# A change to a kernel

A Trainium2 kernel in Tile. Each change is traced through the code before it is run; then its result is given, and at the end why.

## The inputs

From the reference program:

~~~python
D_MODEL = 1024
BATCH = 1
SEQ = 256
DEPTH = 2
DEC_BATCH = 8
DEC_SEQ = 4
PAST_LEN = 2048
PAGE_SIZE = 128
N_EVEN = (DEPTH + 1) // 2
N_ODD = DEPTH // 2
N_SUB = 3
EPS = 1e-6
A_HEADS = 8
A_KV_HEADS = 2
A_HEAD_DIM = 64
A_GROUP = A_HEADS // A_KV_HEADS
WINDOW = 128
ROPE_THETA = 500000.0
ROT_DIM = A_HEAD_DIM // 4
B_WIDTH = D_MODEL // 2
B_BLOCKS = 8
B_BLOCK_DIM = B_WIDTH // B_BLOCKS
CONV_W = 4
RG_C = 8.0
C_HEADS = 8
C_KEY_DIM = D_MODEL // C_HEADS
C_VAL_DIM = D_MODEL // C_HEADS
C_CHUNK = 32
D_FF = ((8 * D_MODEL // 3 + 127) // 128) * 128
A_Q = A_HEADS * A_HEAD_DIM
A_KV = A_KV_HEADS * A_HEAD_DIM
EVEN_IN = A_Q + 2 * A_KV + 2 * B_WIDTH
EVEN_MIX = A_Q + B_WIDTH
C_HK = C_HEADS * C_KEY_DIM
ODD_MIX = C_HEADS * C_VAL_DIM
ODD_IN = 2 * C_HK + 2 * ODD_MIX
kernel_name = 'hybrid_swa_rglru_hgrn2_macaron_step'
~~~

The reference program's inputs, by name, type and shape:

~~~text
x_prompt: float32 [1, 256, 1024]
x_sample: float32 [8, 4, 1024]
c_prompt: float32 [1, 1024]
c_sample: float32 [8, 1024]
cache_k_win: float32 [1, 8, 128, 2, 64]
cache_v_win: float32 [1, 8, 128, 2, 64]
state_conv_rglru: float32 [1, 8, 3, 512]
state_h_rglru: float32 [1, 8, 512]
state_s_hgrn: float32 [1, 8, 8, 128, 128]
norm_pre: float32 [2, 3, 1024]
norm_post: float32 [2, 3, 1024]
ada_w: float32 [2, 3, 1024, 3072]
ada_b: float32 [2, 3, 3072]
ffn1_w_in: float32 [2, 1024, 5632]
ffn1_w_out: float32 [2, 2816, 1024]
ffn2_w_in: float32 [2, 1024, 5632]
ffn2_w_out: float32 [2, 2816, 1024]
even_w_in: float32 [1, 1024, 1792]
even_w_out: float32 [1, 1024, 1024]
attn_sinks: float32 [1, 8]
rg_conv_w: float32 [1, 4, 512]
rg_conv_b: float32 [1, 512]
rg_wa: float32 [1, 8, 64, 64]
rg_ba: float32 [1, 512]
rg_wx: float32 [1, 8, 64, 64]
rg_bx: float32 [1, 512]
rg_lambda: float32 [1, 512]
odd_w_in: float32 [1, 1024, 4096]
odd_w_out: float32 [1, 1024, 1024]
hgrn_lb_logits: float32 [2, 1024]
hgrn_gnorm: float32 [1, 128]
~~~

## The kernel

This version passes the check below. Parts that the changes do not touch are left out, as marked.

~~~python
from contextlib import ExitStack
import numpy as np
import concourse.bass as bass
import concourse.tile as tile
from concourse import mybir
from concourse._compat import with_exitstack
F32 = mybir.dt.float32
F32R = mybir.dt.float32r
I32 = mybir.dt.int32
AF = mybir.ActivationFunctionType
OP = mybir.AluOpType
AX = mybir.AxisListType
D = 1024
NT = 288
NPR = 256
NSQ = 8
TS = 4
NB = 8
FB = 22
SW = 7
PW = 316
CW = 312
X0 = 259
EPS = 1e-6
NEG = -1e30
NSUB = 6
RAW, HL, AW = 2, 5, 3
OUTER, KO = 4, 8
EV = 7.0
CV = (0.5, 1.5)
WARM = (22, 1, 4)
GAP = 0.2
KEEP = 1.5
MARG = 0.1
GAPS = (0.4, 0.3, 2.0, 0.2, 0.3)
SPARE, REST = 5, 3
NCH, NC0 = 12, 8
SPAN = (231, 95, 86, 278, 102, 285)
N_SMALL = 144 + 48 + 48 + 16 + 16 + 8 + 2 + 16 + 1 + 9 + 18
NG = NT // 4
@with_exitstack
def tile_trunk(ctx: ExitStack, tc: tile.TileContext, I: dict, O: dict):
    nc = tc.nc
    SY = nc.sync
    clk = {"t": 0.0, "dma": 0.0, "step": 0.0}
# ... lines 46 to 49 left out
    def ready(*aps):
        t = 0.0
        for ap in aps:
            t = max(t, (ap if isinstance(ap, float) else avail.get(ap.tensor.name, 0.0)) + 0.12)
        return t
    def place(e, r, c):
        q = held[e]
        while q and q[0][1] < clk["t"]:
            q.pop(0)
        i = 0
        while i < len(q) and q[i][0] < r + c:
            r = max(r, q[i][1])
            i += 1
        q.insert(i, (r, r + c))
        return r + c
    def cost(e, name, n, ins, out, kw):
        if e == "V":
            return 0.07 + n / 960
        if e == "G":
            return 0.15 + n / 475
        src = bass.MemoryType.PSUM in str(ins[0].space) if ins else False
        return (0.05 if src else 0.092) + n / 1200
    class Timed:
        def __init__(self, e, key):
            self.e, self.key = e, key
        def __getattr__(self, name):
            f = getattr(self.e, name)
            if "dma" in name:
                return f
            def call(*args, **kw):
                r = f(*args, **kw)
                self.note(name, args, kw)
                return r
            return call
        def note(self, name, args, kw):
# ... lines 85 to 88 left out
            if k == "P":
                n = out.free_size()
                start = max([clk["t"]] + [avail.get(v.tensor.name, 0.0) + 0.12 for v in ins])
                if name == "transpose":
                    c = 0.11
                elif "float32r" in str(ins[0].dtype):
                    c = n / 2400 + 0.003
                elif kw["lhsT"].free_size() <= 32:
                    c = max(n / 2400, 0.02) + 0.04
                elif n <= 64 and kw["lhsT"].free_size() == 64:
                    c = 0.085
                else:
# ... lines 101 to 108 left out
            for o in (out, kw.get("accum_out")):
                if o is not None and o.tensor.name not in parts:
                    avail[o.tensor.name] = max(end, avail.get(o.tensor.name, 0.0)) if o.tensor.name in shared else end
            clk["step"] = max(clk["step"], end)
    V, A, G, T = Timed(nc.vector, "V"), Timed(nc.scalar, "A"), Timed(nc.gpsimd, "G"), Timed(nc.tensor, "P")
    cp = ctx.enter_context(tc.tile_pool(name="cp", bufs=1))
    mp = ctx.enter_context(tc.tile_pool(name="mp", bufs=3))
    wp = ctx.enter_context(tc.tile_pool(name="wp", bufs=3))
    bp = ctx.enter_context(tc.tile_pool(name="bp", bufs=27))
    tp = ctx.enter_context(tc.tile_pool(name="tp", bufs=8))
    sp = ctx.enter_context(tc.tile_pool(name="sp", bufs=4))
    ps = ctx.enter_context(tc.tile_pool(name="ps", bufs=4, space=bass.MemoryType.PSUM))
    def flat(name, dt=F32):
        return bp.tile([128, 2 * PW], dt, tag="b", name=name)
    def dbl(name, dt=F32, w=NT):
        return flat(name, dt).rearrange("p (c t) -> p c t", c=2)[:, :, :w]
    def tmp(name, w=NT):
        return tp.tile([128, PW], F32, tag="t", name=name)[:, :w]
    def small(name, shape, tag=None, bufs=None):
        return sp.tile(shape, F32, tag=tag or "s%d" % int(np.prod(shape[1:])), name=name, bufs=bufs)
    def aux_ps(name):
        return ps.tile([128, 512], F32, tag="ps", name=name, bufs=8)
    cT = cp.tile([128, NB, 32], F32, name="cT")
    sm = cp.tile([128, N_SMALL], F32, name="sm")
    x = cp.tile([128, NB, NT], F32, name="x")
    for b in range(0, NB, 4):
        SY.dma_start(x[:, b:b + 4, :], I["xT"][:, b * NT:(b + 4) * NT].rearrange("p (b t) -> p b t", b=4))
        if b == 0:
            SY.dma_start(cT, I["cT"].rearrange("p (k m) -> p k m", k=NB))
    SY.dma_start(sm, I["small"])
    at = 0
    def take(n):
        nonlocal at
        at += n
        return sm[:, at - n:at]
    adab = take(144)
    gpre = take(48)
    gpost = take(48)
    cw = take(16)
    cb, ba, bx, lam = take(4), take(4), take(4), take(4)
    sinkp = take(8)
# ... lines 150 to 154 left out
    ident = cp.tile([128, 128], F32, name="ident")
    G.dma_start(ident, I["ident"])
    pick = cp.tile([128, 4, 128], F32, name="pick")
    mean1 = cp.tile([128, 32], F32, name="mean1")
    mean2 = cp.tile([128, 32], F32, name="mean2")
    rot = cp.tile([128, 128], F32, name="rot")
    smask2 = cp.tile([32, 2, 16], I32, name="smask2")
    ones = cp.tile([128, 128], F32, name="ones")
    V.memset(ones, 1.0)
    V.memset(mean1, 1.0 / D)
    V.memset(mean2, 2.0 / D)
    G.memset(pick, 0.0)
    for j in range(4):
        G.memset(pick[32 * j:32 * j + 1, j, :], 1.0)
    def warm(n):
        p = aux_ps("warm")[:, :128] if n else None
        for _ in range(n):
            T.matmul(p, lhsT=ones, rhs=ones, start=True, stop=True)
    warm(WARM[0])
    eps = cp.tile([128, 1], F32, name="eps")
    V.memset(eps, EPS)
    gph = cp.tile([128, 48], F32, name="gph")
    for i in range(NSUB):
        V.tensor_scalar(out=gph[:, 8 * i:8 * i + 8], in0=gpost[:, 8 * i:8 * i + 8],
                        scalar1=1.0 if i % 3 == 1 else 0.5, scalar2=None, op0=OP.mult)
    last_table = [None]
    NOSYNC = mybir.DependencyInfo(mybir.DependencyClass.NoSync, mybir.DependencyReason.DATA)
    def act(out, in_, f, **kw):
        r = A.activation(out, in_, f, **kw)
        if last_table[0] is not None:
            tc.add_manual_dep(r.ins, last_table[0], NOSYNC, reason="activation table order")
        last_table[0] = r.ins.name
        return r
    def after(r, prior):
        tc.add_manual_dep(r.ins, prior.ins.name, NOSYNC, reason="order")
        return r
    class Chain:
        def __init__(self, e):
            self.e, self.key, self.last = e, e.key, None
        def __getattr__(self, name):
            def call(*args, **kw):
                r = getattr(self.e, name)(*args, **kw)
                return self.add(r)
            return call
        def add(self, r):
            if self.last is not None:
                after(r, self.last)
            self.last = r
            return r
    sc = cT
    act(sc, cT, AF.Silu)
    sides = []
    def dma_eta(nbytes, free=0.0):
        clk["dma"] = max(clk["dma"], clk["t"] + 1.2, free + 1.2) + nbytes / 0.36e6
        return clk["dma"] + 1.0
    def side(gen, *aps):
        sides.append([max(clk["t"], ready(*aps)), gen])
    def run_sides():
        moved = True
        while moved:
            moved = False
            for e in list(sides):
                if e[0] <= clk["t"]:
                    clk["step"] = clk["t"]
                    r = next(e[1], False)
                    if r is False:
                        sides.remove(e)
                    elif r is None:
                        e[0] = clk["step"] + 0.12
                    elif isinstance(r, float):
                        e[0] = clk["t"] + r
                    else:
                        e[0] = ready(*r) + MARG
                    moved = True
                    break
    def until(*aps, gap=GAP, step=None):
        while ready(*aps) > clk["t"] + gap and (step or ada_ready()):
            if ada_ready():
                (step or ada_next)()
                run_sides()
            elif ready(*aps) > clk["t"] + KEEP:
                warm(1)
            else:
                break
    def drive(main):
        for _ in main:
            run_sides()
            split_some(1)
            ada_pace()
    def drain():
        while sides:
            run_sides()
            if sides:
                fill(min(e[0] for e in sides))
    def fill(t):
        while clk["t"] + GAP < t and ada_ready():
            ada_next()
        clk["t"] = max(clk["t"], t)
# ... lines 253 to 264 left out
    def load_to(u):
        while len(raws) <= min(u, len(units) - 1):
            raw = wp.tile([128, 2048], F32, tag="raw", name="raw", bufs=RAW)
            for o in ((0, 1024) if not raws else (0,)):
                m = 1024 if not raws else 2048
                SY.dma_start(raw[:, o:o + m], units[len(raws)][:, o:o + m])
            n = 2 * (len(raws) - RAW) + 1
            avail[raw.tensor.name] = dma_eta(1 << 20, ready(*splits[n]) if 0 <= n < len(splits) else 0.0)
            raws.append(raw)
    def split_hi(q, a):
        load_to(q // 2)
        hi = wp.tile([128, 1024], F32R, tag="hi", name="whi", bufs=HL)
        lo = wp.tile([128, 1024], F32R, tag="lo", name="wlo", bufs=HL)
        splits.append((hi, lo))
        return a.activation(hi, raws[q // 2][:, 1024 * (q % 2):1024 * (q % 2) + 1024], AF.Copy)
    def split_lo(q, v):
        hi, lo = splits[q]
        return v.tensor_tensor(out=lo, in0=raws[q // 2][:, 1024 * (q % 2):1024 * (q % 2) + 1024], in1=hi.bitcast(F32),
                               op=OP.subtract)
    def split_to(q):
        while len(splits) <= min(q, nhalf - 1):
            n = len(splits)
            a, v = split_hi(n, A), split_lo(n, V)
            if "prior" in clk:
                after(a, clk["prior"][0])
                after(v, clk["prior"][1])
    def get_w(load=True):
        q = oldest[0] = wat[0]
        wat[0] += 1
        split_to(q)
        if load:
            load_to(q // 2 + RAW)
        return splits[q]
    def split_some(steps):
        rest[0] -= steps
        if rest[0] <= 0 and len(splits) < min(oldest[0] + HL, nhalf):
            split_to(len(splits))
            rest[0] = REST
    def mm3(out, w, o, hk, first, last):
        wh, wl = w[0][:, o:o + 128], w[1][:, o:o + 128]
        T.matmul(out, lhsT=wh, rhs=hk[:, 0, :], start=first, stop=False)
        T.matmul(out, lhsT=wh, rhs=hk[:, 1, :], start=False, stop=False)
        T.matmul(out, lhsT=wl, rhs=hk[:, 0, :], start=False, stop=last)
    def proj_in(n, hk, done, first=None):
        outer = OUTER
        if first:
            wat[0], oldest[0] = outer, 0
        else:
            ws = [get_w(False) for _ in range(outer)]
            oldest[0] = wat[0] - outer
        rest[0] = SPARE
        pp = [aux_ps(f"pj{j}")[:, :NT] for j in range(outer)]
        def high(k):
            o = 128 * k
            until(h_times[k, 0], gap=GAP if k else GAPS[4], step=ada_half)
            clk["t"] = max(clk["t"], ready(h_times[k, 0]))
            for j in range(outer):
                T.matmul(pp[j], lhsT=ws[j][0][:, o:o + 128], rhs=hk[k][:, 0, :], start=k == 0, stop=False)
                T.matmul(pp[j], lhsT=ws[j][1][:, o:o + 128], rhs=hk[k][:, 0, :], start=False, stop=False)
        def low(k):
            until(h_times[k, 1], gap=GAP, step=ada_half)
            clk["t"] = max(clk["t"], ready(h_times[k, 1]))
            for j in range(outer):
                T.matmul(pp[j], lhsT=ws[j][0][:, 128 * k:128 * k + 128], rhs=hk[k][:, 1, :], start=False, stop=k == NB - 1)
        for k in range(NB):
            if first:
                first(k, pp)
            else:
                high(k)
                if k:
                    low(k - 1)
            yield
        if not first:
            low(NB - 1)
        for j in range(outer):
            done(j, pp[j])
        for j in range(outer, n):
            w = get_w()
            p = aux_ps(f"pj{j}")[:, :NT]
            until(*w)
            for k in range(NB):
                mm3(p, w, 128 * k, hk[k], k == 0, k == NB - 1)
                yield
            done(j, p)
    def proj_out(nk, hk, done, late):
        for b in range(NB):
            p = aux_ps(f"y{b}")[:, :NT]
            for k in range(nk):
                o = (b * nk + k) % 8
                if o == 0:
                    w = get_w()
                    until(*w)
                if b == 0:
                    until(hk[k])
                mm3(p, w, 128 * o, hk[k], k == 0, k == nk - 1)
                if b == NB - 1 and k == nk - 3:
                    late()
                yield
            done(b, p)
    def split_x(src, hk):
        A.activation(hk[:, 0, :], src, AF.Copy)
        V.tensor_tensor(out=hk[:, 1, :], in0=src, in1=hk[:, 0, :].bitcast(F32), op=OP.subtract)
    mods = {}
    chunks = [(i, c) for i in range(NSUB) for c in range(NCH)]
    aw = []
    ada_st = {"n": 0, "acc": None, "rate": None, "next": 0.0, "limit": 0, "half": None}
    def ada_load_to(n):
        while len(aw) <= min(n, len(chunks) - 1):
            i, c = chunks[len(aw)]
            w = wp.tile([128, 2048], F32, tag="aw", name=f"aw{i}_{c}", bufs=AW)
            SY.dma_start(w, I["w_ada"][i, c])
            avail[w.tensor.name] = t = dma_eta(1 << 20)
            aw.append((w, t))
    def mod_of(i):
        if i not in mods:
            mods[i] = (mp.tile([128, 24, 9], F32, tag="mod", name=f"mod{i}", bufs=3),
                       mp.tile([128, 8, 9], F32, tag="modA", name=f"modA{i}", bufs=3),
                       mp.tile([128, 8, 9], F32, tag="modG", name=f"modG{i}", bufs=3))
        return mods[i]
    def ada_ready():
        if ada_st["half"]:
            return True
        n = ada_st["n"]
        if n >= len(chunks) or n >= ada_st["limit"]:
            return False
        ada_load_to(n)
        return aw[n][1] <= clk["t"]
    def ada_finish(i, g, acc):
        mod, mA, mG = mod_of(i)
        if clk["t"] < clk.get("hold", 0.0):
            yield clk["hold"] - clk["t"] + 0.01
        asb = flat("asb")[:, :512]
        A.activation(asb, acc, AF.Copy)
        yield [asb]
        pt = aux_ps("adaT")
        o, nj = (16, 2) if g else (0, 4)
        for b in range(4):
            if g:
                T.matmul(pt[:, 18 * b:18 * b + 18], lhsT=asb[:, 128 * b:128 * b + 128], rhs=foldg, start=True, stop=True)
            else:
                T.transpose(pt[:, 128 * b:128 * (b + 1)], asb[:, 128 * b:128 * (b + 1)], ident)
        m = 9 if g else 32
        V.tensor_tensor(
            out=mod[:, o:o + 4 * nj, :].rearrange("p (j b) m -> p b j m", b=4),
            in0=pt[:, :4 * nj * m].rearrange("p (b j m) -> p b j m", b=4, j=nj)[:, :, :, 0:9],
            in1=adab[:, 24 * i + o:24 * i + o + 4 * nj].rearrange("p (j b) -> p b j", b=4).unsqueeze(3)
            .to_broadcast([128, 4, nj, 9]),
            op=OP.add)
        V.scalar_tensor_tensor(out=mG if g else mA, in0=mod[:, 8 + 8 * g:16 + 8 * g, :], scalar=1.0,
                               in1=(gph if g else gpre)[:, 8 * i:8 * i + 8].unsqueeze(2).to_broadcast([128, 8, 9]),
                               op0=OP.add, op1=OP.mult)
    def ada_next():
        if ada_st["half"]:
            ada_rest()
        else:
            for _ in ada_steps(1):
                pass
    def ada_half():
        if ada_st["half"]:
            ada_rest()
        else:
            ada_st["half"] = ada_steps(2)
            next(ada_st["half"])
    def ada_rest():
        for _ in ada_st["half"]:
            pass
        ada_st["half"] = None
    def ada_steps(parts):
# ... lines 433 to 437 left out
        if c in (0, NC0):
            ada_st["acc"] = aux_ps(f"ada{i}{g}")
        acc = ada_st["acc"]
        w = aw[n][0]
        m = 512 // parts
        for q in range(parts):
            if q:
                yield
            for j in range(4):
                k = 2 * (c - NC0) + j // 2 if g else c
                T.matmul(acc[32 * j:32 * j + 32, m * q:m * q + m], lhsT=sc[:, k, :],
                         rhs=w[:, 512 * j + m * q:512 * j + m * q + m],
                         start=c in (0, NC0) and q == 0, stop=c in (NC0 - 1, NCH - 1) and q == parts - 1)
        ada_load_to(n + AW)
        if c in (NC0 - 1, NCH - 1):
            side(ada_finish(i, g, acc))
    def ada_plan(goal, span):
        goal = min(goal, len(chunks))
        left = goal - ada_st["n"]
        ada_st["rate"] = span / left if left > 0 else None
        ada_st["goal"] = goal
        ada_st["limit"] = goal + NCH
        ada_st["next"] = clk["t"] + (ada_st["rate"] or 0)
    def ada_pace():
        if ada_st["rate"] and clk["t"] >= ada_st["next"] and ada_st["n"] < ada_st["goal"] and ada_ready():
            ada_next()
            ada_st["next"] += ada_st["rate"]
    def ada_need(n):
        while ada_st["n"] < n or ada_st["half"]:
            ada_next()
            run_sides()
        drain()
    def table(f):
        return act(small("tab", [128, 1]), eps, f)
    def seqs(a):
        return a[:, NPR:NT].rearrange("p (s t) -> p s t", t=TS)
    def seqb(m):
        return m[:, 1:9].unsqueeze(2).to_broadcast([128, NSQ, TS])
    def rsqrt(ms, n, name):
        u, w = tmp(name), tmp(name + "w")
        V.tensor_scalar(out=w, in0=ms, scalar1=1.0 / n, scalar2=EPS, op0=OP.mult, op1=OP.add)
        act(u, ms, AF.Abs_reciprocal_sqrt, bias=eps, scale=1.0 / n)
        V.tensor_tensor(out=w, in0=w, in1=u, op=OP.mult)
        V.scalar_tensor_tensor(out=w, in0=w, scalar=-0.5, in1=u, op0=OP.mult, op1=OP.mult)
        V.scalar_tensor_tensor(out=u, in0=w, scalar=1.5, in1=u, op0=OP.add, op1=OP.mult)
        return u
    def narrow(name):
        return small(name, [128, NG], tag="nr", bufs=8)
    def sums(out, t, first, last, m=None):
        for j in range(4):
            T.matmul(out[32 * j:32 * j + 32, :], lhsT=mean1 if m is None else m, rhs=t[:, NG * j:NG * j + NG],
                     start=first, stop=last)
    def refine(u, w, v, add=None):
        t = narrow("nt")
        if add is None:
            v.tensor_tensor(out=t, in0=w, in1=u, op=OP.mult)
        else:
            v.scalar_tensor_tensor(out=t, in0=w, scalar=add, in1=u, op0=OP.add, op1=OP.mult)
        v.scalar_tensor_tensor(out=t, in0=t, scalar=-0.5, in1=u, op0=OP.mult, op1=OP.mult)
        v.scalar_tensor_tensor(out=u, in0=t, scalar=1.5, in1=u, op0=OP.add, op1=OP.mult)
    def root(w, a, name, **kw):
        u = narrow(name)
        r = act(u, w, AF.Abs_reciprocal_sqrt, **kw)
        if a:
            a.add(r)
        return u
    def spread(u, name, gap):
        until(u, gap=gap, step=ada_half)
        p = aux_ps(name)[:, :NT]
        for j in range(4):
            T.matmul(p[:, NG * j:NG * j + NG], lhsT=pick[:, j, :], rhs=u, start=True, stop=True)
        return p
    def x_stats(prior):
        w = small("xw", [128, NG], tag="xw", bufs=2)
        clk["xw"] = w
        yield 12.0
        t0 = flat("xsq")[:, :2 * NT]
        for b in range(0, NB, 2):
            t = flat("xsq")[:, :2 * NT] if b else t0
            after(A.activation(t, x[:, b:b + 2, :].rearrange("p c t -> p (c t)"), AF.Square), prior)
            if b:
                G.tensor_tensor(out=t0, in0=t0, in1=t, op=OP.add)
        yield
        p = aux_ps("xms")[:, :NG]
        for c in range(2):
            sums(p, t0[:, NT * c:NT * c + NT], c == 0, c == 1)
        V.tensor_scalar(out=w, in0=p, scalar1=EPS, scalar2=None, op0=OP.add)
    def h_tiles():
        hp = [mp.tile([128, 2, 2, NT], F32R, tag=f"h{u}", name=f"h{u}", bufs=1) for u in range(NB // 2)]
        for t in hp:
            parts[t.tensor.name] = {}
        return hp, [hp[b // 2][:, b % 2] for b in range(NB)]
    h_times = {}
    def h_mark(b, lo):
        h_times[b, lo] = clk["end"]
    def pre(i, iv, ivx, ys, v, a, g):
        mod, mA, _ = mods[i]
        hp, hk = h_tiles()
        vt = {}
        def view(b, n, t):
            return t[:, b:b + n, :] if n > 1 else t[:, b, :]
        def wide(p, n):
            return p.unsqueeze(1).to_broadcast([128, n, NT]) if n > 1 else p
        def update(b, n):
            y, xb = ys(b, n), view(b, n, x)
            v.tensor_tensor(out=y, in0=y, in1=wide(iv, n), op=OP.mult)
            v.tensor_tensor(out=xb, in0=xb, in1=y, op=OP.add)
        def scale(b, n):
            t = dbl(f"hv{b}") if n > 1 else tmp(f"hv{b}").unsqueeze(1)
            for q in range(n):
                vt[b + q] = (t, q)
            v.tensor_tensor(out=t if n > 1 else t[:, 0, :], in0=view(b, n, x), in1=wide(ivx, n), op=OP.mult)
            ts = t[:, :, NPR:].rearrange("p b (s t) -> p b s t", t=TS)
            for m, op in ((mA, OP.mult), (mod, OP.add)):
                g.tensor_tensor(out=ts, in0=ts, in1=m[:, b:b + n, 1:9].unsqueeze(3).to_broadcast([128, n, NSQ, TS]), op=op)
            for q in range(n):
                c = b + q
                p = t[:, q, :NPR]
                a.activation(hk[c][:, 0, :NPR], p, AF.Identity, scale=mA[:, c, 0:1], bias=mod[:, c, 0:1])
                if q == 0:
                    a.activation(hp[b // 2][:, b % 2:b % 2 + n, 0, NPR:], t[:, :, NPR:], AF.Copy)
                h_mark(c, 0)
                a.activation(p, p, AF.Identity, scale=mA[:, c, 0:1], bias=mod[:, c, 0:1])
        def low(b, n):
            h = hp[b // 2][:, b % 2:b % 2 + n]
            v.tensor_tensor(out=h[:, :, 1, :], in0=vt[b][0], in1=h[:, :, 0, :].bitcast(F32), op=OP.subtract)
            for q in range(n):
                h_mark(b + q, 1)
        update(0, 1)
        scale(0, 1)
        update(1, 1)
        scale(1, 1)
        low(0, 1)
        update(2, 2)
        scale(2, 2)
        low(1, 1)
        update(4, 2)
        scale(4, 2)
        low(2, 2)
        update(6, 2)
        scale(6, 2)
        low(4, 2)
        low(6, 2)
        return hk
    def pre_first():
        mod, mA, _ = mod_of(0)
        hp, hk = h_tiles()
        adab1 = cp.tile([128, 8], F32, name="adab1")
        V.tensor_scalar(out=adab1, in0=adab[:, 8:16], scalar1=1.0, scalar2=None, op0=OP.add)
        dv, da, dg = Chain(V), Chain(A), Chain(G)
        blocks, asb, vt = {}, {}, {}
        def ada_block(c):
            blocks[c] = wp.tile([128, 2048], F32, tag="aw", name=f"awf{c}", bufs=AW)
            SY.dma_start(blocks[c], I["w_ada"][0, c])
            avail[blocks[c].tensor.name] = dma_eta(1 << 20)
        def ada(c):
            acc = aux_ps(f"adaf{c}")[:, :256]
            for k in range(NB):
                j = k % 4
                T.matmul(acc[32 * j:32 * j + 32, :], lhsT=sc[:, k, :], rhs=blocks[c][:, 256 * k:256 * k + 256],
                         start=k < 4, stop=k >= 4)
            if c + AW < NB:
                ada_block(c + AW)
            if c == 0:
                load_to(1)
            if c + AW == NB - 1:
                load_to(2)
            asb[c] = tmp("asf", 256)
            da.activation(asb[c], acc, AF.Copy)
        def turn(c):
            pt = aux_ps("adaT")
            for q in range(2):
                T.matmul(pt[:, 9 * q:9 * q + 9], lhsT=asb[c][:, 128 * q:128 * q + 128], rhs=fold, start=True, stop=True)
            dv.tensor_scalar(out=mA[:, c, :], in0=pt[:, 9:18], scalar1=adab1[:, c:c + 1], scalar2=gpre[:, c:c + 1],
                             op0=OP.add, op1=OP.mult)
            dv.tensor_scalar(out=mod[:, c, :], in0=pt[:, 0:9], scalar1=adab[:, c:c + 1], scalar2=None, op0=OP.add)
        def scale(c):
            vt[c] = tmp(f"hv{c}")
            dv.tensor_tensor(out=vt[c], in0=x[:, c, :], in1=clk["ivx"], op=OP.mult)
        def shape(c):
            ts, p = seqs(vt[c]), vt[c][:, :NPR]
            for m, op in ((mA, OP.mult), (mod, OP.add)):
                dg.tensor_tensor(out=ts, in0=ts, in1=seqb(m[:, c, :]), op=op)
            da.activation(hk[c][:, 0, :NPR], p, AF.Identity, scale=mA[:, c, 0:1], bias=mod[:, c, 0:1])
            da.activation(hk[c][:, 0, NPR:], vt[c][:, NPR:], AF.Copy)
            h_mark(c, 0)
            da.activation(p, p, AF.Identity, scale=mA[:, c, 0:1], bias=mod[:, c, 0:1])
        def low(c):
            dv.tensor_tensor(out=hk[c][:, 1, :], in0=vt[c], in1=hk[c][:, 0, :].bitcast(F32), op=OP.subtract)
            h_mark(c, 1)
        def begin():
            w = small("xw", [128, NG], tag="xw", bufs=2)
            clk["xw"] = w
            da.add(table(AF.Abs_reciprocal_sqrt))
            p = aux_ps("xms")[:, :NG]
            for b in range(0, NB, 2):
                t = flat("xsq")[:, :2 * NT]
                xb = x[:, b:b + 2, :].rearrange("p c t -> p (c t)")
                if b % 4 == 0:
                    da.activation(t, xb, AF.Square)
                else:
                    dv.tensor_tensor(out=t, in0=xb, in1=xb, op=OP.mult)
                for c in range(2):
                    sums(p, t[:, NT * c:NT * c + NT], b + c == 0, b + c == NB - 1)
            dv.tensor_scalar(out=w, in0=p, scalar1=EPS, scalar2=None, op0=OP.add)
            u = root(w, da, "xiv")
            refine(u, w, dv)
            ada(0)
            warm(WARM[1])
            turn(0)
            clk["ivx"] = spread(u, "xivb", 99.0)
            split_hi(0, da)
            warm(WARM[2])
            scale(0)
            shape(0)
            split_lo(0, dv)
            scale(1)
        def step(k, pp):
            if k == 0:
                begin()
            elif k + 1 < NB:
                ada(k + 1)
            o = 512 * (k % 2)
            wh, wl = splits[k // 2]
            clk["t"] = max(clk["t"], ready(h_times[k, 0]))
            def mms(w, q):
                for j in range(4):
                    T.matmul(pp[j], lhsT=w[:, o + 128 * j:o + 128 * j + 128], rhs=hk[k][:, q, :],
                             start=k == 0 and q == 0 and w is wh, stop=k == NB - 1 and q == 1)
            mms(wh, 0)
            if 0 < k < NB - 1:
                turn(k + 1)
            mms(wl, 0)
            if k == 0:
                ada(1)
            low(k)
            if k % 2 == 0 and k < 6:
                split_hi(k // 2 + 1, da)
                split_lo(k // 2 + 1, dv)
            if k + 2 < NB:
                scale(k + 2)
            clk["t"] = max(clk["t"], ready(h_times[k, 1]))
            mms(wh, 1)
            if k == 0:
                turn(1)
            if k + 1 < NB:
                shape(k + 1)
            if k == NB - 1:
                da.add(table(AF.Silu))
                clk["prior"] = (da.last, dv.last)
                ada_st["n"] = NC0
                ada_plan(NCH + NC0, SPAN[0])
                tick = small("tick", [128, 1], tag="tick", bufs=1)
                clk["pool"] = G.tensor_copy(tick, mA[:, NB - 1, 0:1])
        ada_block(0)
        load_to(0)
        for c in range(1, AW):
            ada_block(c)
        aw.extend([None] * NC0)
        return hk, step
    def out_proj(i, nk, hk):
        mG = mods[i][2]
        final = i == NSUB - 1
        quads = []
        ss = tp.tile([128, 3, NT], F32, tag="yss", name="yss", bufs=1)
        st = {}
        ns = 1 if final else 3
        dv, da, dg = Chain(V), Chain(A), Chain(G)
        def ys(b, n=1):
            q = quads[b // 4][:, b % 4 // 2]
            return q[:, b % 2, :] if n == 1 else q
        def done(b, p):
            v, a = (dv, da) if b == NB - 1 else (V, A)
            ts = [ss[:, q, :] if b == 0 else tmp(f"ysq{q}") for q in range(ns)]
            a.activation(ts[0], p, AF.Square)
            if b % 4 == 0:
                quads.append(mp.tile([128, 2, 2, NT], F32, tag=f"h{2 + b // 4}", name=f"yg{b}", bufs=1))
            y = ys(b)
            pp, g = p[:, :NPR], mG[:, b, 0:1]
            def prompt():
                a.activation(y[:, :NPR], pp, AF.Copy, scale=g)
            def sample():
                v.tensor_tensor(out=seqs(y), in0=seqs(p), in1=seqb(mG[:, b, :]), op=OP.mult)
            if b < NB - 1 or final:
                prompt()
                sample()
                if not final:
                    v.tensor_tensor(out=ts[1], in0=x[:, b, :], in1=y, op=OP.mult)
                    a.activation(ts[2], y, AF.Square)
            else:
                def rest():
                    ysm = y[:, NPR:]
                    v.tensor_tensor(out=ts[1][:, NPR:], in0=x[:, b, NPR:], in1=ysm, op=OP.mult)
                    a.activation(ts[2][:, :NPR], pp, AF.Square, scale=g)
                    a.activation(ts[2][:, NPR:], ysm, AF.Square)
                    prompt()
                st["rest"] = rest
                v.scalar_tensor_tensor(out=ts[1][:, :NPR], in0=pp, scalar=g, in1=x[:, b, :NPR], op0=OP.mult, op1=OP.mult)
                sample()
            if 0 < b < NB - 2:
                for q in range(ns):
                    e = V if q == 1 else G
                    e.tensor_tensor(out=ss[:, q, :], in0=ss[:, q, :], in1=ts[q], op=OP.add)
            st[b] = ts
        def late():
            if not final:
                ada_need(NCH * (i + 1) + NC0)
            st["y"] = aux_ps("yms")[:, :NG]
            acc = [ss[:, q, :] for q in range(ns)]
            sums(st["y"], acc[0], True, False)
            sums(st["y"], st[NB - 2][0], False, False)
            if not final:
                st["x"] = aux_ps("xyms")
                for t in (acc, st[NB - 2]):
                    for q in (1, 2):
                        sums(st["x"][:, NG * (q - 1):NG * q], t[q], t is acc and q == 1, False, mean2 if q == 1 else None)
        drive(proj_out(nk, hk, done, late))
        until(st[NB - 1][0], gap=GAPS[0], step=ada_half)
        sums(st["y"], st[NB - 1][0], False, True)
        u = root(st["y"], da, "yiv", bias=eps)
        if not final:
            st["rest"]()
        refine(u, st["y"], dv, EPS)
        if not final:
            until(st[NB - 1][1], gap=GAPS[1], step=ada_half)
            sums(st["x"][:, 0:NG], st[NB - 1][1], False, False, mean2)
            until(st[NB - 1][2], gap=GAPS[1], step=ada_half)
            sums(st["x"][:, NG:2 * NG], st[NB - 1][2], False, True)
        if final:
            iv = spread(u, "yivb", GAPS[2])
            ivs = tp.tile([128, NT], F32, tag="ivs", name="yivs", bufs=1)
            def mult(b, e):
                y = ys(b)
                e.tensor_tensor(out=y, in0=y, in1=ivs if e is dg else iv, op=OP.mult)
            def add(b, e):
                e.tensor_tensor(out=x[:, b, :], in0=x[:, b, :], in1=ys(b), op=OP.add)
            da.activation(ivs, iv, AF.Copy)
            for b in (0, 2):
                for f in (mult, add):
                    f(b, dv)
                    f(b + 1, dv)
            for f, b, e in ((mult, 5, dg), (mult, 4, dv), (mult, 6, dg), (add, 4, dv), (add, 6, dg), (add, 5, dv),
                            (mult, 7, dg), (add, 7, dg)):
                f(b, e)
            for b, n in ((0, 2), (2, 2), (6, 1), (4, 1), (7, 1), (5, 1)):
                SY.dma_start(O["x"][:, b * NT:(b + n) * NT], x[:, b:b + n, :].rearrange("p b t -> p (b t)"))
            return None
        r = narrow("xv")
        dv.tensor_tensor(out=r, in0=st["x"][:, NG:2 * NG], in1=u, op=OP.mult)
        dv.tensor_tensor(out=r, in0=st["x"][:, 0:NG], in1=r, op=OP.add)
        dv.tensor_tensor(out=r, in0=r, in1=u, op=OP.mult)
        dv.tensor_tensor(out=r, in0=r, in1=clk["xw"], op=OP.add)
        ux = root(r, da, "xiv")
        refine(ux, r, dv)
        iv = spread(u, "yivb", GAPS[2])
        ivx = spread(ux, "xivb", GAPS[3])
        hk = pre(i + 1, iv, ivx, ys, dv, da, dg)
        clk["busy"] = clk["end"]
        da.add(table(AF.Sigmoid if i % 3 == 0 else AF.Silu))
        clk["prior"] = (da.last, dv.last)
        clk["hold"] = clk["busy"]
        if i < NSUB - 2:
            side(x_stats(da.last))
        return hk
    def ffn(hk, first=None):
        g2 = []
        st = {}
        def done(j, p):
            if j % 2 == 0:
                s = tmp("fs")
                act(s, p, AF.Silu)
                st["s"] = s
            else:
                m = st["s"]
                V.tensor_tensor(out=m, in0=m, in1=p, op=OP.mult)
                t = dbl(f"mh{j}", F32R)
                split_x(m, t)
                g2.append(t)
        drive(proj_in(2 * FB, hk, done, first))
        if first:
            softplus_neg()
            lower_bound()
        table(AF.Abs_reciprocal_sqrt)
        return g2
    sp8 = cp.tile([128, 4], F32, name="sp8")
    sp16 = cp.tile([128, 4], F32, name="sp16")
    def softplus_neg():
        n, e, z, z2, acc = [cp.tile([128, 4], F32, name=f"sp_{q}") for q in "nezqa"]
        V.tensor_scalar(out=n, in0=lam, scalar1=-1.0, scalar2=None, op0=OP.mult)
        V.tensor_tensor(out=e, in0=n, in1=lam, op=OP.max)
        act(e, e, AF.Exp, scale=-1.0)
        V.tensor_scalar(out=z, in0=e, scalar1=2.0, scalar2=None, op0=OP.add)
        V.reciprocal(z, z)
        V.tensor_tensor(out=z, in0=z, in1=e, op=OP.mult)
        V.tensor_tensor(out=z2, in0=z, in1=z, op=OP.mult)
        V.memset(acc, 2.0 / 19)
        for q in range(17, 0, -2):
            V.tensor_tensor(out=acc, in0=acc, in1=z2, op=OP.mult)
            V.tensor_scalar(out=acc, in0=acc, scalar1=2.0 / q, scalar2=None, op0=OP.add)
        V.tensor_tensor(out=acc, in0=acc, in1=z, op=OP.mult)
        V.tensor_scalar(out=n, in0=n, scalar1=0.0, scalar2=None, op0=OP.max)
        V.tensor_tensor(out=acc, in0=acc, in1=n, op=OP.add)
        V.tensor_scalar(out=sp8, in0=acc, scalar1=-8.0, scalar2=None, op0=OP.mult)
        V.tensor_scalar(out=sp16, in0=acc, scalar1=-16.0, scalar2=None, op0=OP.mult)
    def rope(p, dst, cos, sin, after=None):
        xs = tmp("rx")
        A.activation(xs, p, AF.Copy)
        yield
        pr = aux_ps("rp")[:, :NT]
        T.matmul(pr, lhsT=rot, rhs=xs, start=True, stop=True)
        V.tensor_tensor(out=dst, in0=xs, in1=cos, op=OP.mult)
        V.tensor_tensor(out=xs, in0=pr, in1=sin, op=OP.mult)
        V.tensor_tensor(out=dst, in0=dst, in1=xs, op=OP.add)
        if after:
            after()
    def transposes(src, cols, name):
        pt = aux_ps(name)
        for c, (o, n) in enumerate(cols):
            T.transpose(pt[:n, 128 * c:128 * (c + 1)], src[:, o:o + n], ident)
        return pt
    TOK3 = [(0, 128), (128, 128), (256, 32)]
    def token_major(src, name):
        pt = transposes(src, TOK3, name)
        t = flat(name)[:, :384]
        A.activation(t[:, :256], pt[:, :256], AF.Copy)
        A.activation(t[:32, 256:], pt[:32, 256:384], AF.Copy)
        return t
    def groups(t, o):
        return t[:, o:o + SW * NSQ].rearrange("p (s g) -> p s g", g=SW)
    def softmax_rows(pss, mask, hg, nk, sink, name):
        s = flat(name)[:, :hg * nk].rearrange("p (h k) -> p h k", h=hg)
        V.scalar_tensor_tensor(out=s, in0=pss, scalar=0.125, in1=mask.unsqueeze(1).to_broadcast([128, hg, nk]),
                               op0=OP.mult, op1=OP.add)
        mx = small("mx", [128, hg])
        V.tensor_reduce(out=mx, in_=s, axis=AX.X, op=OP.max)
        V.tensor_tensor(out=mx, in0=mx, in1=sink, op=OP.max)
        V.tensor_scalar(out=mx, in0=mx, scalar1=-1.0, scalar2=None, op0=OP.mult)
# ... lines 875 to 878 left out
        V.tensor_tensor(out=es, in0=sink, in1=mx, op=OP.add)
        act(es, es, AF.Exp)
        V.tensor_tensor(out=den, in0=den, in1=es, op=OP.add)
        V.reciprocal(den, den)
        V.tensor_tensor(out=s, in0=s, in1=den.unsqueeze(2).to_broadcast([128, hg, nk]), op=OP.mult)
        return s
    def even_mixer(hk):
        kch = [flat(f"kc{c}") for c in range(2)]
        vch = [flat(f"vc{c}") for c in range(2)]
        hst = small("hst", [128, 4, NSQ], tag="hst", bufs=1)
        def load(dst, src):
            after(G.dma_start(dst, src), clk["pool"])
# ... lines 891 to 924 left out
        def v_side(p):
            A.activation(vv, p, AF.Copy)
            yield
            vts["t"] = token_major(vv, "vt")
            G.dma_start(O["v_new"], vv[:, 128:288])
# ... lines 930 to 1002 left out
        def attention():
            yield qq
            op1 = aux_ps("pv1")
            side(att_prompt(1, 0, op1, False))
            yield EV
            side(att_prompt(1, 2, op1, True))
            yield EV
            side(att_prompt(0, 0, aux_ps("pv0"), True))
            yield EV
            side(att_sample())
# ... lines 1013 to 1095 left out
    lb = cp.tile([128, 8], F32, name="lb")
    oml = cp.tile([128, 8], F32, name="oml")
    def lower_bound():
        m, e0, e1 = [cp.tile([128, 8], F32, name=f"lb_{q}") for q in "mab"]
        l0, l1 = lbl[:, 0:8], lbl[:, 8:16]
        V.tensor_tensor(out=m, in0=l0, in1=l1, op=OP.max)
        V.tensor_tensor(out=e0, in0=l0, in1=m, op=OP.subtract)
        V.tensor_tensor(out=e1, in0=l1, in1=m, op=OP.subtract)
        act(e0, e0, AF.Exp)
        act(e1, e1, AF.Exp)
        V.tensor_tensor(out=m, in0=e0, in1=e1, op=OP.add)
        V.reciprocal(m, m)
        V.tensor_tensor(out=e0, in0=e0, in1=m, op=OP.mult)
        V.tensor_tensor(out=e1, in0=e1, in1=m, op=OP.mult)
        V.tensor_tensor(out=lb, in0=e0, in1=e1, op=OP.add)
        V.tensor_tensor(out=lb, in0=lb, in1=e0, op=OP.subtract)
        V.tensor_scalar(out=oml, in0=lb, scalar1=-1.0, scalar2=1.0, op0=OP.mult, op1=OP.add)
    ended = set()
    def halves(t, n, half):
        return t[:, :, :n].rearrange("p a (n c h) -> p a n c h", c=2, h=half)
    def tree(p, Fp, Kp, Qp, vt, lmask, sel, osb):
        acc = dbl("acc")
# ... lines 1118 to 1123 left out
            d = aux_ps("dg")
# ... lines 1125 to 1132 left out
        V.tensor_tensor(out=Qp, in0=Qp, in1=Fp, op=OP.mult)
# ... lines 1134 to 1136 left out
        for l in range(1, 8):
# ... lines 1138 to 1153 left out
            Tn = tmp("Tn").rearrange("p (a n) -> p a n", a=2) if l != 2 else \
                tp.tile([128, 2, 72], F32, tag="T2", name="T2", bufs=2)
# ... lines 1156 to 1218 left out
    def tree_states(p, Kp, Qp, S0, T2, vt, xs_):
# ... lines 1220 to 1229 left out
        V.tensor_tensor(out=ks[64:96], in0=pk[64:96, :256], in1=ks[64:96].bitcast(F32), op=OP.subtract)
# ... lines 1231 to 1242 left out
        for a in range(2):
            vh = tp.tile([128, PW], F32R, tag="t", name="vh")[:, :128]
# ... lines 1245 to 1262 left out
    def v_token(p, out):
        vs = flat("vs")[:, :384]
        A.activation(vs[:, :256], p[:, :256], AF.Copy)
        A.activation(vs[:, 256:].rearrange("p (j t) -> p j t", j=4), p[:, 256:288].unsqueeze(1).to_broadcast([128, 4, 32]), AF.Copy)
        yield
        pt = aux_ps("vtp")
        for c in range(3):
            T.transpose(pt[:, 128 * c:128 * (c + 1)], vs[:, 128 * c:128 * (c + 1)], ident)
        t = flat("vt")[:, :384]
        A.activation(t, pt[:, :384], AF.Copy)
        out.append(t)
# ... lines 1274 to 1311 left out
        def gated(q, g, out):
            while q // 2 not in ended:
                yield 1.0
            o = osb[q // 2][:, q % 2, :]
            V.tensor_tensor(out=o, in0=o, in1=g, op=OP.mult)
            split_x(o, out)
# ... lines 1318 to 1337 left out
def _prepare(a):
    f32 = np.float32
    def blocks(w, cols):
        k, n = w.shape
        return np.ascontiguousarray(w.reshape(k // 128, 128, n // cols, cols).transpose(2, 1, 0, 3))
    def feat(v):
        return v.reshape(-1, 128).T
# ... lines 1345 to 1363 left out
    def units(w):
        b = blocks(w, 128)
        n = b.shape[0]
        return b.reshape(n // 2, 2, 128, -1).transpose(0, 2, 1, 3).reshape(n // 2, 128, -1)
# ... lines 1368 to 1402 left out
    pos = np.concatenate([np.arange(NPR), np.tile(2048 + np.arange(TS), NSQ)]).astype(f32)
# ... lines 1404 to 1423 left out
    def level(n, l):
        half = 1 << l
        t = np.array([u for u in range(n) if (u // half) % 2])
        s = np.arange(n)
        return ((s[:, None] // (2 * half) == t[None, :] // (2 * half)) & ((s[:, None] // half) % 2 == 0)).astype(np.int32)
# ... lines 1429 to 1436 left out
_OUTS = {"x": (128, NB * NT), "rg": (128, 144), "k_old": (128, NSQ, 124), "v_old": (124, NSQ, 128),
         "k_new": (128, 160), "v_new": (128, 160), "s_p": (8, 128, 128),
         "s_s": (8, 128, 1024)}
def kernel(**inputs):
# ... lines 1441 to 1444 left out
    ins = {k: nc.dram_tensor(f"in_{k}", v.shape, mybir.dt.from_np(v.dtype), kind="ExternalInput").ap()
           for k, v in arrays.items()}
    outs = {k: nc.dram_tensor(f"out_{k}", s, F32, kind="ExternalOutput").ap() for k, s in _OUTS.items()}
# ... lines 1448 to 1469 left out
~~~

## The check

Each version is built for the chip and then run in the instruction-level simulator with its race detector on. The run must end, and the outputs must be finite and agree with the reference within bounds. A version can fail by a data race, a semaphore race, a deadlock, NaN or inf, wrong values, a read of memory that it has not written, or a refusal by the build. The simulator fills memory that was never written with NaN and refuses most reads of bytes that still belong to an earlier tile. Tile gives a tile its slot at its first write; tiles of one tag take their slots in the order in which the code first writes them, while other ready work may be reordered; a deadlock over slots is found when the kernel is built.

## Change 1, to the kernel above

~~~diff
--- before.py
+++ after.py
@@ -131,10 +131,9 @@
     cT = cp.tile([128, NB, 32], F32, name="cT")
     sm = cp.tile([128, N_SMALL], F32, name="sm")
     x = cp.tile([128, NB, NT], F32, name="x")
+    SY.dma_start(cT, I["cT"].rearrange("p (k m) -> p k m", k=NB))
     for b in range(0, NB, 4):
         SY.dma_start(x[:, b:b + 4, :], I["xT"][:, b * NT:(b + 4) * NT].rearrange("p (b t) -> p b t", b=4))
-        if b == 0:
-            SY.dma_start(cT, I["cT"].rearrange("p (k m) -> p k m", k=NB))
     SY.dma_start(sm, I["small"])
     at = 0
     def take(n):
@@ -174,9 +173,10 @@
     eps = cp.tile([128, 1], F32, name="eps")
     V.memset(eps, EPS)
     gph = cp.tile([128, 48], F32, name="gph")
-    for i in range(NSUB):
-        V.tensor_scalar(out=gph[:, 8 * i:8 * i + 8], in0=gpost[:, 8 * i:8 * i + 8],
-                        scalar1=1.0 if i % 3 == 1 else 0.5, scalar2=None, op0=OP.mult)
+    def half_gains():
+        for i in range(NSUB):
+            V.tensor_scalar(out=gph[:, 8 * i:8 * i + 8], in0=gpost[:, 8 * i:8 * i + 8],
+                            scalar1=1.0 if i % 3 == 1 else 0.5, scalar2=None, op0=OP.mult)
     last_table = [None]
     NOSYNC = mybir.DependencyInfo(mybir.DependencyClass.NoSync, mybir.DependencyReason.DATA)
     def act(out, in_, f, **kw):
@@ -392,7 +392,7 @@
     def ada_finish(i, g, acc):
         mod, mA, mG = mod_of(i)
         if clk["t"] < clk.get("hold", 0.0):
-            yield clk["hold"] - clk["t"] + 0.01
+            yield clk["hold"] - clk["t"] + 3.0
         asb = flat("asb")[:, :512]
         A.activation(asb, acc, AF.Copy)
         yield [asb]
@@ -511,13 +511,14 @@
         w = small("xw", [128, NG], tag="xw", bufs=2)
         clk["xw"] = w
         yield 12.0
-        t0 = flat("xsq")[:, :2 * NT]
+        acc = tp.tile([128, 3, NT], F32, tag="yss", name="xss", bufs=1)
+        t0 = acc.rearrange("p c t -> p (c t)")[:, :2 * NT]
         for b in range(0, NB, 2):
             t = flat("xsq")[:, :2 * NT] if b else t0
             after(A.activation(t, x[:, b:b + 2, :].rearrange("p c t -> p (c t)"), AF.Square), prior)
             if b:
                 G.tensor_tensor(out=t0, in0=t0, in1=t, op=OP.add)
-        yield
+        yield 40.0
         p = aux_ps("xms")[:, :NG]
         for c in range(2):
             sums(p, t0[:, NT * c:NT * c + NT], c == 0, c == 1)
@@ -583,8 +584,7 @@
         mod, mA, _ = mod_of(0)
         hp, hk = h_tiles()
         adab1 = cp.tile([128, 8], F32, name="adab1")
-        V.tensor_scalar(out=adab1, in0=adab[:, 8:16], scalar1=1.0, scalar2=None, op0=OP.add)
-        dv, da, dg = Chain(V), Chain(A), Chain(G)
+        dv, da = Chain(V), Chain(A)
         blocks, asb, vt = {}, {}, {}
         def ada_block(c):
             blocks[c] = wp.tile([128, 2048], F32, tag="aw", name=f"awf{c}", bufs=AW)
@@ -598,8 +598,8 @@
                          start=k < 4, stop=k >= 4)
             if c + AW < NB:
                 ada_block(c + AW)
-            if c == 0:
-                load_to(1)
+                if c == 0:
+                    load_to(1)
             if c + AW == NB - 1:
                 load_to(2)
             asb[c] = tmp("asf", 256)
@@ -617,7 +617,7 @@
         def shape(c):
             ts, p = seqs(vt[c]), vt[c][:, :NPR]
             for m, op in ((mA, OP.mult), (mod, OP.add)):
-                dg.tensor_tensor(out=ts, in0=ts, in1=seqb(m[:, c, :]), op=op)
+                dv.tensor_tensor(out=ts, in0=ts, in1=seqb(m[:, c, :]), op=op)
             da.activation(hk[c][:, 0, :NPR], p, AF.Identity, scale=mA[:, c, 0:1], bias=mod[:, c, 0:1])
             da.activation(hk[c][:, 0, NPR:], vt[c][:, NPR:], AF.Copy)
             h_mark(c, 0)
@@ -628,7 +628,6 @@
         def begin():
             w = small("xw", [128, NG], tag="xw", bufs=2)
             clk["xw"] = w
-            da.add(table(AF.Abs_reciprocal_sqrt))
             p = aux_ps("xms")[:, :NG]
             for b in range(0, NB, 2):
                 t = flat("xsq")[:, :2 * NT]
@@ -639,6 +638,8 @@
                     dv.tensor_tensor(out=t, in0=xb, in1=xb, op=OP.mult)
                 for c in range(2):
                     sums(p, t[:, NT * c:NT * c + NT], b + c == 0, b + c == NB - 1)
+            da.add(table(AF.Abs_reciprocal_sqrt))
+            dv.tensor_scalar(out=adab1, in0=adab[:, 8:16], scalar1=1.0, scalar2=None, op0=OP.add)
             dv.tensor_scalar(out=w, in0=p, scalar1=EPS, scalar2=None, op0=OP.add)
             u = root(w, da, "xiv")
             refine(u, w, dv)
@@ -655,8 +656,6 @@
         def step(k, pp):
             if k == 0:
                 begin()
-            elif k + 1 < NB:
-                ada(k + 1)
             o = 512 * (k % 2)
             wh, wl = splits[k // 2]
             clk["t"] = max(clk["t"], ready(h_times[k, 0]))
@@ -665,23 +664,24 @@
                     T.matmul(pp[j], lhsT=w[:, o + 128 * j:o + 128 * j + 128], rhs=hk[k][:, q, :],
                              start=k == 0 and q == 0 and w is wh, stop=k == NB - 1 and q == 1)
             mms(wh, 0)
+            mms(wl, 0)
+            low(k)
             if 0 < k < NB - 1:
                 turn(k + 1)
-            mms(wl, 0)
-            if k == 0:
-                ada(1)
-            low(k)
-            if k % 2 == 0 and k < 6:
-                split_hi(k // 2 + 1, da)
-                split_lo(k // 2 + 1, dv)
-            if k + 2 < NB:
-                scale(k + 2)
+                shape(k + 1)
             clk["t"] = max(clk["t"], ready(h_times[k, 1]))
             mms(wh, 1)
             if k == 0:
+                ada(1)
                 turn(1)
-            if k + 1 < NB:
-                shape(k + 1)
+                shape(1)
+            if k + 2 < NB:
+                ada(k + 2)
+                scale(k + 2)
+            if k % 2 == 0 and k < 6:
+                split_hi(k // 2 + 1, da)
+            elif k < 6:
+                split_lo(k // 2 + 1, dv)
             if k == NB - 1:
                 da.add(table(AF.Silu))
                 clk["prior"] = (da.last, dv.last)
@@ -754,6 +754,11 @@
         drive(proj_out(nk, hk, done, late))
         until(st[NB - 1][0], gap=GAPS[0], step=ada_half)
         sums(st["y"], st[NB - 1][0], False, True)
+        added = []
+        if final:
+            for b in range(4):
+                added.append(aux_ps(f"xo{b}")[:, :NT])
+                T.matmul(added[b], lhsT=ident, rhs=x[:, b, :], start=True, stop=False)
         u = root(st["y"], da, "yiv", bias=eps)
         if not final:
             st["rest"]()
@@ -766,20 +771,24 @@
         if final:
             iv = spread(u, "yivb", GAPS[2])
             ivs = tp.tile([128, NT], F32, tag="ivs", name="yivs", bufs=1)
-            def mult(b, e):
-                y = ys(b)
-                e.tensor_tensor(out=y, in0=y, in1=ivs if e is dg else iv, op=OP.mult)
-            def add(b, e):
-                e.tensor_tensor(out=x[:, b, :], in0=x[:, b, :], in1=ys(b), op=OP.add)
-            da.activation(ivs, iv, AF.Copy)
-            for b in (0, 2):
-                for f in (mult, add):
-                    f(b, dv)
-                    f(b + 1, dv)
-            for f, b, e in ((mult, 5, dg), (mult, 4, dv), (mult, 6, dg), (add, 4, dv), (add, 6, dg), (add, 5, dv),
-                            (mult, 7, dg), (add, 7, dg)):
-                f(b, e)
-            for b, n in ((0, 2), (2, 2), (6, 1), (4, 1), (7, 1), (5, 1)):
+            def mult(b, n):
+                y = ys(b, n)
+                dv.tensor_tensor(out=y, in0=y, in1=iv.unsqueeze(1).to_broadcast([128, n, NT]) if n > 1 else iv, op=OP.mult)
+            for b in (0, 2, 4):
+                mult(b, 2)
+                if b == 0:
+                    da.activation(ivs, iv, AF.Copy)
+                    y = ys(7)
+                    dg.tensor_tensor(out=y, in0=y, in1=ivs, op=OP.mult)
+                    dg.tensor_tensor(out=x[:, 7, :], in0=x[:, 7, :], in1=y, op=OP.add)
+                if b < 4:
+                    for q in (b, b + 1):
+                        T.matmul(added[q], lhsT=ident, rhs=ys(q), start=False, stop=True)
+                        da.activation(x[:, q, :], added[q], AF.Copy)
+            dv.tensor_tensor(out=x[:, 4:6, :], in0=x[:, 4:6, :], in1=ys(4, 2), op=OP.add)
+            mult(6, 1)
+            dv.tensor_tensor(out=x[:, 6, :], in0=x[:, 6, :], in1=ys(6), op=OP.add)
+            for b, n in ((0, 2), (7, 1), (2, 2), (4, 2), (6, 1)):
                 SY.dma_start(O["x"][:, b * NT:(b + n) * NT], x[:, b:b + n, :].rearrange("p b t -> p (b t)"))
             return None
         r = narrow("xv")
@@ -815,6 +824,7 @@
                 g2.append(t)
         drive(proj_in(2 * FB, hk, done, first))
         if first:
+            half_gains()
             softplus_neg()
             lower_bound()
         table(AF.Abs_reciprocal_sqrt)
~~~

### Trace

1. The hunks, in order.
 - `cT` DMA moves ahead of the two `x` DMAs on `SY`; same bytes.
 - The six writes of `gph` move into `half_gains()`.
 - `ada_finish` hold yield goes from 0.01 to 3.0.
 - `x_stats`: `t0` moves from tag "b" to tag "yss" (bufs 1, 3*288 floats); later yield becomes 40.0.
 - `pre_first`: `adab1` moves into `begin`; `dg` is dropped; `load_to(1)` is nested; the table load moves after the squares; `shape` uses `dv`.
 - `step`: new order of `ada`, `turn`, `shape`, `scale`, `split_hi`, `split_lo`.
 - Final `out_proj`: four PSUM tiles `xo0..3` take `ident` times x, then `ident` times y; ScalarE copies into `x`; new DMA order.
 - `ffn`: `half_gains()` is called after `drive(...)` when `first`.

2. `cT`. The write still precedes `act(sc, cT, AF.Silu)`, and `x` is loaded before `begin` squares it. Closed by the retained DMA lines.

3. `gph`. Its only printed writer is now `half_gains`, called after `drive(proj_in(2 * FB, hk, done, first))`. Its printed reader is in `ada_finish`: `in1=(gph if g else gpre)[:, 8 * i:8 * i + 8]`. Does `ada_finish(0, 1, acc)` get traced inside that drive?

4. At k = 7, `step` sets `ada_st["n"] = NC0` (8) and calls `ada_plan(NCH + NC0, SPAN[0])`: goal 20, left 12, rate 231/12 = 19.25 us, limit 32. Chunks 8, 9, 10, 11 are i = 0, c = 8..11, the g half. At the pace alone they fall at about 19.25, 38.5, 57.75 and 77 us after the plan. `until(*w)` can only bring them earlier.

5. The length of the drive after the plan: `n = 2 * FB = 44`, `outer = 4`, so j = 4..43 gives 40 blocks of 8 `mm3` calls, each followed by a yield. An F32R matmul of 288 columns is priced `n / 2400 + 0.003` = 0.123 us; three make 0.369 us. 40 * 8 * 0.369 = 118 us. `drive` runs `run_sides()` and `ada_pace()` after every yield. So chunk 11 is issued at about 77 us, some 41 us before the drive ends.

6. Could `ada_ready` hold it back? It needs `aw[n][1] <= clk["t"]`. A 1 MiB load is priced 2.9 us plus about 2.2 us, and the chunks are 19 us apart; weight loads use 0.5 MiB per 2.95 us block, about 1.5 us of DMA time. The load is not the limit. The body at lines 433 to 437 of `ada_steps` is left out, as is part of `note`; the printed part still shows `if c in (NC0 - 1, NCH - 1): side(ada_finish(i, g, acc))` at c = 11.

7. Could the side wait past the drive? "hold" is first set in `out_proj` after `pre`, so `clk.get("hold", 0.0)` is 0 and the 3.0 yield is not taken. `yield [asb]` waits for one copy of 512 columns, under 1 us. Then the V instruction that makes `mG` is traced, reading `gph[:, 0:8]`. The call `half_gains()` stands later in the code. Tile derives dependencies from traced order, so this read has no producer; the later write is only ordered behind it. Reordering ready work cannot turn it into a read-after-write. The bytes of `gph` have no writer before this read. No other printed line writes them.

8. A cross-check from the consumer: `out_proj(0)` reads `mG[:, b, :]` in `done(0)` after 22 steps, about 8 us after the drive. So the printed schedule expects the finish by then, consistent with step 5.

9. `x_stats` in "yss": does its accumulator collide with `ss`? `ss` of the previous projection ends its reads in `late`, and x_stats writes 12 us later. Its own sums come about 52 us after start. The first FFN-type projection after it lasts 118 us. The odd mixer has 32 blocks (94 us). For the even mixer, 14 blocks are 41 us plus mixing work that is partly left out; if `ss` were written before the sums, one slot would be asked of two live tiles. The margin there cannot be settled from printed lines.

10. `pre_first` order. k = 0: `begin` does `ada(0)`, `turn(0)`, `scale(0)`, `shape(0)`, `scale(1)`; then `ada(1)`, `turn(1)`, `shape(1)`, `ada(2)`, `scale(2)`. k = 1: `turn(2)`, `shape(2)`, then `ada(3)`, `scale(3)`. k = 6: `turn(7)`, `shape(7)`, with `ada(7)` and `scale(7)` from k = 5. k = 7 adds none. `adab1` is written in `begin` before `turn(0)`. Each producer precedes its reader.

11. Splits: hi at k = 0, 2, 4 and lo at k = 1, 3, 5, both for index 1, 2, 3; `splits[k // 2]` is first used at k = 2, 4, 6. `load_to(2)` comes in `ada(4)`, now at k = 2, and reuses raw slot 0, whose last reader `split_lo(1)` was at k = 1. Closed.

12. Final `out_proj`: `start=True` with `ident` then `start=False` with `ys(q)`, each `xo` tile alone in its own bank. The Trainium skill's PSUM page says the first matmul clears the bank's bits and a later one without the flag accumulates, so the sum x + y*iv forms. Banks: `yms`, four `xo`, `yivb` make six of eight. The GpSimd products use `ivs` in SBUF, not PSUM. `x[:, q, :]` is rewritten only after its matmul read. Blocks 0..7 are each stored once. Closed.

13. Weighing: the read of `gph` before any write follows from the code order and is met in the first FFN, on every schedule; step 9 is only possible. NaN in `mG` would be the consequence if the read were let through. The forecast is a failure by a read of memory not yet written.

Verdict before the run: it reads memory that it has not written, or goes out of bounds (chance of passing: 5 in 100).

### Result

The version read memory that it had not written, or went out of bounds.

~~~text
RuntimeError: Attempt to read data for sbuf tensor gph_126 (id: 17) accessed memory that's uninitialized
~~~

## Trying a fix

Step 7 found this fault: the `mG` instruction of `ada_finish(0, 1, acc)` reads `gph[:, 0:8]` before `half_gains()` is traced, and the message's uninitialized tensor is that `gph`, printed as `gph_126` (id: 17). The repair must trace the six writes before chunk 11 can start that side.

~~~diff
--- before.py
+++ after.py
@@ -686,4 +686,5 @@
                 da.add(table(AF.Silu))
                 clk["prior"] = (da.last, dv.last)
+                half_gains()
                 ada_st["n"] = NC0
                 ada_plan(NCH + NC0, SPAN[0])
@@ -825,5 +826,4 @@
         drive(proj_in(2 * FB, hk, done, first))
         if first:
-            half_gains()
             softplus_neg()
             lower_bound()
~~~

The writes of `gph` now stand at k = NB - 1, before `ada_plan` lets any gate chunk run, so every `ada_finish` follows them and they still stay out of the start. Six small V instructions add about 0.5 us to the modelled V timeline, and no tile is added. The remaining risk is a fault hidden by the first one, or the shared "yss" slot of step 9, whose margin in the even mixer rests partly on left-out lines. Chance of passing: 84 in 100.

The patched version passed the check.

The run confirms that writing `gph` at k = NB - 1, before `ada_plan`, removes the unwritten read; the patched version was not run on a chip. The patch cures the fault and adds no wait beyond the one the reader needs. It gives up only the later place in `ffn`; the six writes stay out of the setup. The end of `begin()` would serve as well. The "yss" margin raised no failure in this run.

## Why change 1 failed

A read takes as its producer only a write traced before it; a write traced later can only be ordered behind the read. The rule comes from the way Tile tracks accesses, and the passing run agrees with it.

The earlier kernel ran the same loop during setup, before any generator could be traced.

A chip would be harmed: `mG` of sub-layer 0 would be built from whatever those SBUF bytes held, and `out_proj` multiplies by it.

The trace in hindsight. Steps 3 to 7 decided it, and they hold: the reader was found in `ada_finish`, its chunk was placed inside the drive, and the write was seen to come later in the code. Step 9 misprices the FFN-type projection: its 118 us is step 5's count for the 40 blocks from j = 4 on, while all 44 blocks come to about 130 us. The longer time only widens the margin there, and the doubt about the even mixer is untouched.

Those times rest on a clock whose code in `note` is partly left out, and on `ada_steps`, also partly left out. The message bears out the order they gave.

Step 9 left open whether `x_stats` and `ss` can meet in tag "yss". The patched version keeps that code and passed the check, so no such failure arises there. It also keeps the reordered start and the new final projection of steps 10 to 12.

To carry over. When the initialisation of a constant tile is moved later, find every reader, including those in generators run from inside a drive loop, and use the pacing numbers to work out whether one is traced before the new place of the write.
